# A change to a kernel

A Trainium2 kernel in raw Bass. Each change is traced through the code before it is run; then its result is given, and at the end why.

## The inputs

From the reference program:

~~~python
D_MODEL = 1024
BATCH = 1
SEQ = 512
DEPTH = 1
D_MIX = D_MODEL
EPS = 1e-6
ROPE_THETA = 10000.0
MLA_HEADS = 8
MLA_QK_NOPE = 64
MLA_QK_ROPE = 32
MLA_QK_DIM = MLA_QK_NOPE + MLA_QK_ROPE
MLA_V_DIM = 64
MLA_Q_RANK = 256
MLA_KV_RANK = 128
MLA_WIDTH = MLA_HEADS * MLA_V_DIM
ATTN_BLOCK = 128
RET_HEADS = 8
RET_HEAD_DIM = 64
RET_WIDTH = RET_HEADS * RET_HEAD_DIM
RET_CHUNK = 128
IN_SPLITS = (
    MLA_Q_RANK,
    MLA_KV_RANK,
    MLA_QK_ROPE,
    RET_WIDTH, RET_WIDTH, RET_WIDTH, RET_WIDTH,
)
IN_COLS = sum(IN_SPLITS)
PEER_HEADS = 8
PEER_N_KEYS = 128
PEER_N_EXPERTS = PEER_N_KEYS * PEER_N_KEYS
PEER_KEY_DIM = 256
PEER_HALF = PEER_KEY_DIM // 2
PEER_TOPK = 16
PEER_TOKEN_BLOCK = 128
DEPTH_2 = 2
N_MIXERS = 4
NORM_EPS = 1e-6
HEAD_DIM = 64
NEG_INF = -1e30
POOL_WINDOWS = (2, 4, 8, 16)
POOL_GROUP = D_MODEL // len(POOL_WINDOWS)
DIFF_HEADS = D_MODEL // (2 * HEAD_DIM)
DIFF_SUBLN_EPS = 1e-5
Q_BLOCK = 128
LRU_WIDTH = D_MODEL
LRU_BLOCKS = D_MODEL // HEAD_DIM
def setup_inputs(seed=0):
    out = dict(first_inputs(seed))
    for name, value in second_inputs(seed + 1).items():
        if name != "x":
            out[name + "_2"] = value
    return out
def setup_inputs(seed=0):
    import zlib
    import numpy as np
    out = dict(_drawn_inputs(seed))
    spreads = {}
    factors = {'g_q_norm': 8.0,
     'g_kv_norm': 3.652,
     'g_ret_norm': 11.146,
     'diff_lam_q1_2': 3.364,
     'ffn_conv_b_2': 4.471,
     'g_norm2': 4.142,
     'diff_lam_k2_2': 2.808}
    for name, (base, spread) in spreads.items():
        noise = np.random.default_rng([zlib.crc32(name.encode()), seed]).standard_normal(out[name].shape)
        drawn = base * np.exp(spread * noise) if base else spread * noise
        out[name] = jnp.asarray(drawn.astype(out[name].dtype))
    for name, factor in factors.items():
        out[name] = (out[name] * factor).astype(out[name].dtype)
    return out
~~~

## The kernel

This version passes the check below. Parts that the changes do not touch are left out, as marked.

~~~python
from contextlib import ExitStack
import numpy as np
import concourse.bass as bass
from concourse import mybir
F32 = mybir.dt.float32
F32R = mybir.dt.float32r
I32 = mybir.dt.int32
U32 = mybir.dt.uint32
ACT = mybir.ActivationFunctionType
ALU = mybir.AluOpType
AX = mybir.AxisListType.X
P = 128
D, T = 1024, 512
KT, TT = D // P, T // P
EPS = 1e-6
ROPE_THETA = 10000.0
MLA_H, NOPE, ROPE, MLA_V, Q_RANK = 8, 64, 32, 64, 256
MLA_QK = NOPE + ROPE
RET_H, RET_D = 8, 64
PEER_H, PEER_KEYS, TOPK = 8, 128, 16
N_EXP = PEER_KEYS * PEER_KEYS
DIFF_H, HD = 8, 64
# ... lines 23 to 30 left out
CHUNK, STAGES, SLOTS = 2048, 2, 4
C_LAT, C_KV, C_RQK, C_RG, C_RV = 0, 1, 2, 6, 8
C_UQ, C_UKV, C_OUT, C_QUERY, C_PEER = 10, 11, 12, 16, 24
# ... lines 34 to 47 left out
ONES, IDENT, SWAP64, SWAP96, BLOCKMEAN, CAUSAL, IOTA = range(7)
NTAB = 7
TB = 32
SP = 128
# ... lines 52 to 67 left out
        self.eng, self.sem, self.n = eng, sem, 0
# ... lines 69 to 72 left out
def build(nc, A, O):
    out = O.get("out")
    with ExitStack() as ctx:
        def sb(name, shape, dt=F32, scope=ctx):
            return scope.enter_context(nc.sbuf_tensor("sb_" + name, shape, dt))
        def sem(name):
            return ctx.enter_context(nc.semaphore(name))
        def sems(stage, *names):
            return {n: sem(stage + "_" + n) for n in names}
# ... lines 82 to 84 left out
        stage = [sb(f"stage{i}", [P, CHUNK]) for i in range(STAGES)]
# ... lines 86 to 88 left out
        tab = sb("tab", [P, NTAB, P])
# ... lines 90 to 93 left out
        scr = sb("scr", [P, 9, T])
# ... lines 95 to 100 left out
        sc = small[:, 8:8 + KT]
        ps = ctx.enter_context(nc.psum_tensor("ps", [P, 8, T], F32))
        def col(name, i=0, n=1):
            o, m = VEC[name]
            assert i + n <= m
            return vec[:, o + i:o + i + n]
        with ExitStack() as s1:
            ada = [sb(f"ada{i}", [P, CHUNK], scope=s1) for i in range(4)]
            ada_sum1 = sb("ada_sum1", [P, CHUNK], scope=s1)
# ... lines 110 to 129 stand in the diff
            ga = [sb(f"ga{i}", [P, 2, TD], scope=s4) for i in range(2)]
            rows = [sb(f"rows{i}", [P, D], scope=s4) for i in range(2)]
            tok = sb("tok", [P, D], scope=s4)
# ... lines 133 to 135 left out
            with ExitStack() as s5:
# ... lines 137 to 166 left out
        both = tab[:, IDENT, :] if SLOT_GROUPS == 1 else sinkv[:, 0:SP]
        PAD = 8
# ... lines 169 to 172 left out
        with ExitStack() as s9:
            dqk = sb("dqk", [P, 16, T], scope=s9)
            dv = sb("dv", [P, TT, D], scope=s9)
            rope_d = sb("rope_d", [P, 2, T], scope=s9)
            dsw = sb("dsw", [P, 2, T], scope=s9)
        with ExitStack() as s10:
# ... lines 179 to 185 left out
            lastH, lastL = (sb(n, [P, T], F32R, scope=s10) for n in ("lastH", "lastL"))
        wd = A["w_scratch"]
        gd = A["g_scratch"]
# ... lines 189 to 194 stand in the diff
        w_begun = sem("w_begun")
        s_ada = sems("ada", "silu", "exp", "summed", "cols", "mod")
        s_norm = sems("norm", "diag", "spread", "sq", "sum", "rec", "root", "xr", "t", "hi", "lo")
        NORMS = (("norm1", KT, 1), ("normq", 2, 1), ("normkv", 1, 1), ("norm2", KT, 1), ("final1", KT, 0),
                 ("mix0", KT, 0), ("ffn0", KT, 1), ("mix1", KT, 1), ("ffn1", KT, 1), ("final2", KT, 0))
        NORM_GAIN = {"normq": "g_q", "normkv": "g_kv", "final1": "g_final", "mix0": "mix0", "ffn0": "ffn0",
                     "mix1": "mix1", "ffn1": "ffn1", "final2": "final"}
        COLUMN = ('norm1', 'norm2', 'mix1', 'final2')
        RUNNING = ('norm2', 'ffn1', 'mix1', 'final2')
# ... lines 204 to 210 stand in the diff
            for t in range(TT):
                m = pe.matmul(ps[:, bank + t, 0:weights.shape[1]], sq[:, t * P:(t + 1) * P], weights, start=first,
                              stop=last)
            return m
        FOLDED = ("ffn0", "mix1", "ffn1")
# ... lines 216 to 222 stand in the diff
                if n == name:
                    return at
                if n == "mix0" and what in ("sq", "sum"):
                    continue
                if what in ("rec", "root"):
                    at += 1
                elif what == "xr":
                    at += 0 if n in NORM_GAIN else tiles
                elif what == "t":
                    at += tiles if n in NORM_GAIN and n not in FOLDED else 0
                else:
                    at += tiles * split if what in ("hi", "lo") else tiles
        s_tab = sems("ropetab", "arg", "sin")
        s_turn = sems("turn", "proj", "copied", "perm", "roped")
        s_rp = sems("rproj", "proj", "gate", "value")
        s_rt = sems("ret", "scores", "decayed", "y", "ycopied", "ld0", "ld1", "ld2", "ld3")
        s_rn = sems("retn", "mean", "cent", "sq", "var", "rec", "root", "scaled", "spread", "gexp", "gated", "yn", "hi", "lo")
        s_mr = sems("mrope", "proj", "copied", "perm", "roped", "kr")
        s_mk = sems("mkv", "k", "kcopied", "v", "vcopied")
        s_ma = sems("mla", "scores", "negmax", "exp", "probs", "trans", "pt", "o", "hi", "lo")
        s_wo = sems("wout", "proj", "added")
        s_q = sems("query", "keys", "proj", "copied", "scores", "scopied", "top", "negbest", "gexp", "chosen",
                   "trans", "tcopied")
        s_w = sems("wbuild", "hits", "prod", "copied", "st0", "st1")
        s_u = sems("units", "a", "gelu", "st0", "st1")
        s_g = sems("rows", "tok", "copied", "at", "ld0", "ld1", "ld2", "ld3", "used", "gelu", "out")
        def row_landed(r, i=0, per=0):
            return 16 * (r // 4 + 1) + 4 * per * i
        s_e = sems("peer", "wg0", "wg1", "ga0", "ga1", "wa", "hi", "lo", "o", "added")
        s_p = sems("pool", "win", "proj", "added")
        s_f = sems("ffn", "proj", "conv", "gelu", "act", "hi", "lo", "o", "added")
# ... lines 254 to 260 left out
        def load(sp, c, src, c0=None):
# ... lines 262 to 297 left out
        def three(pe, dst, lh, ll, rh, rl, first, last, begins=False):
# ... lines 299 to 303 left out
        def product(pe, k, dst, cols, nkt, width, rH, rL, done, begins, arriving=None, inside=None):
# ... lines 305 to 328 left out
        def mla_bank(u):
            return (0, 1, 6, 7)[u % 4]
        def mla_row(u):
# ... lines 332 to 337 stand in the diff
            return t % 4
        def pair_columns(m):
            return sinkv[:, 22 - 2 * m:30 - 2 * m]
# ... lines 341 to 344 left out
        def _(sp):
            sp.dma_start(vec[:, :], A["vectors"]).then_inc(ld_const, 16)
            sp.dma_start(tab[:, :, :], A["tables"]).then_inc(ld_const, 16)
            sp.dma_start(xT[:, :, :], A["x_l"]).then_inc(ld_x, 16)
            for k in range(KT - 1):
                if k >= 4:
                    sp.wait_ge(s_ada["summed"], 2 * (k - 3))
                sp.dma_start(ada[k % 4][:, :], A["w_ada_l"][k]).then_inc(ld_ada[k % 4], 16)
            sp.wait_ge(s_ada["summed"], KT)
            for j in range(2):
                half = slice(j * D, (j + 1) * D)
                if j == 1:
                    sp.wait_ge(s_ada["summed"], KT + 2)
                sp.dma_start(ada[3][:, half], A["w_ada_l"][KT - 1][:, half]).then_inc(ld_ada[3 - 2 * j], 16)
# ... lines 359 to 362 left out
                         A["lams"].broadcast_to([P, 4 * HD])).then_inc(ld_const, 16)
            for k in range(8):
# ... lines 365 to 377 stand in the diff
            sp.dma_start(posi[:, :], A["positions_l"][:, T:2 * T].broadcast_to([P, T])).then_inc(ld_const, 16)
            load(sp, C_QUERY, A["w_query_l"][0])
# ... lines 380 to 454 left out
        def _(act):
            def norm(name, src, nkt, shifts=None, dstH=None, dstL=None, ready=None, mod_at=None,
                     late=None, pairs=False, squares=True, squared=None, beside=()):
                s = s_norm
                for k in range(nkt if squares else 0):
                    if ready:
                        act.wait_ge(ready[0], ready[1] + (k // 2 * 2 + 2 if pairs else k + 1))
                    if k >= 2 and name not in RUNNING:
                        act.wait_ge(s["sum"], n_at(name, "sum") + k - 1)
                    act.activation(square(k) if name in RUNNING else scr[:, k % 2, :], src(k),
                                   ACT.Square).then_inc(s["sq"], 1)
                    if name in FOLDED and not late:
                        act.activation(dstH[:, k, :], src(k), ACT.Identity,
                                       scale=col(NORM_GAIN[name], k)).then_inc(s["hi"], 1)
                if late:
                    act.wait_ge(*late)
                    for k in range(nkt):
                        act.activation(dstH[:, k, :], src(k), ACT.Identity,
                                       scale=col(NORM_GAIN[name], k)).then_inc(s["hi"], 1)
                if squared:
                    squared()
                if name == "mix1":
                    for c in beside:
                        split_hi_at(act, c)
                    beside = ()
                if name == "mix1":
                    return
                act.wait_ge(s["rec"], n_at(name, "rec") + 1)
                of, to = (colr[:, 1, :], colr[:, 2, :]) if name in COLUMN else (scr[:, 4, :], scr[:, 3, :])
                act.activation(to, of, ACT.Sqrt).then_inc(s["root"], 1)
                for c in beside:
                    split_hi_at(act, c)
                if mod_at:
                    act.wait_ge(s_ada["mod"], mod_at)
                if name in FOLDED:
                    return
                if name in NORM_GAIN:
                    for k in range(nkt if dstH is not None else 0):
                        act.wait_ge(s["t"], n_at(name, "t") + k + 1)
                        act.activation(dstH[:, k, :], norm_out(k), ACT.Copy).then_inc(s["hi"], 1)
                    return
                for k in range(nkt):
                    act.wait_ge(s["xr"], n_at(name, "xr") + k + 1)
                    act.activation(dstH[:, k, :], square(k), ACT.Identity, bias=shifts(k)).then_inc(s["hi"], 1)
            def rope_tables(n, tabs):
                for q in range(2):
                    act.wait_ge(s_tab["arg"], 2 * n + q + 1)
                    act.activation(tabs(q), tabs(q), ACT.Sin).then_inc(s_tab["sin"], 1)
            act.wait_ge(ld_const, 32)
            act.activation(sc1[:, :], col("c", 0, 8), ACT.Exp, scale=-1.0).then_inc(s_ada["exp"], 1)
            act.wait_ge(ld_x, 16)
            norm("norm1", lambda k: xT[:, k, :], KT, lambda k: mod[:, k:k + 1],
# ... lines 507 to 509 left out
            def load_decay(h):
                if h >= 4:
                    act.wait_ge(s_rt["decayed"], 2 * TT * (h // 2 - 1))
                act.dma_start(decay4[h % 4], A["decays"][h]).then_inc(s_rt[f"ld{h % 4}"], 16)
            act.wait_ge(s_norm["lo"], n_at("norm1", "lo") + KT)
            load_decay(0)
            load_decay(1)
            for t in range(4):
                n = P if t < 3 else MLA_QK
                act.wait_ge(s_turn["proj"], t + 1)
# ... lines 520 to 525 stand in the diff
                if t >= 2:
                    act.wait_ge(s_turn["roped"], 8 * late + t - 1)
                for q in range(4):
                    src, dst = slice(32 * (q ^ 1), 32 * (q ^ 1) + 32), slice(32 * q, 32 * q + 32)
                    op = act.activation(swapped(t, late)[dst, :], ps[src, bank, :], ACT.Copy)
                op.then_inc(s_turn["perm"], 1)
            for t in range(8):
                if t % 2 == 0:
                    split_hi_at(act, C_RQK + t // 2 + 2)
# ... lines 535 to 557 stand in the diff
                    load_decay(2 * m + 5)
# ... lines 559 to 564 stand in the diff
                act.wait_ge(s_rn["cent"], b + 1)
                act.activation(qk[:, 4 + 2 * b:6 + 2 * b, :], qk[:, 2 * b:2 * b + 2, :], ACT.Square
                               ).then_inc(s_rn["sq"], 1)
            act.wait_ge(s_rn["rec"], 1)
            act.activation(scr[0:RET_H, 3, :], scr[0:RET_H, 2, :], ACT.Sqrt).then_inc(s_rn["root"], 1)
# ... lines 570 to 585 stand in the diff
                h, qt = u // TT, u % TT
                act.wait_ge(s_ma["trans"], u + 1)
                if u >= TT:
                    act.wait_ge(s_ma["o"], u - TT + 1)
                act.activation(scr[:, 2:2 + qt + 1, qt * P:(qt + 1) * P],
                               ps[:, 2 + u % 2, 0:(qt + 1) * P].rearrange("p (k n) -> p k n", n=P),
                               ACT.Copy).then_inc(s_ma["pt"], 1)
                if qt == 0 and h >= 1 and h % 2 == 0:
                    mla_hi(h // 2 - 1)
            def mla_hi(m):
                act.wait_ge(s_ma["o"], 2 * TT * (m + 1))
                act.activation(hH[:, m, :], ps[:, 4 + m % 2, :], ACT.Copy).then_inc(s_ma["hi"], 1)
            for u in range(MLA_H * TT):
# ... lines 599 to 604 left out
                act.activation(scr[:, mla_row(u), 0:n], ps[:, mla_bank(u), 0:n], ACT.Exp, bias=stats[:, 1, u:u + 1],
                               scale=MLA_QK ** -0.5, accum_out=stats[:, 2, u:u + 1]).then_inc(s_ma["exp"], 1)
# ... lines 607 to 610 left out
            def out_squares(name, c, at):
                split_hi_at(act, c + 2)
                split_hi_at(act, c + 3)
                for k in range(KT):
                    act.wait_ge(s_wo["added"], at + k + 1)
                    act.activation(square(k), xT[:, k, :], ACT.Square).then_inc(s_norm["sq"], 1)
# ... lines 617 to 817 left out
        def _(dve):
# ... lines 819 to 825 left out
            def refine(var, first, tmp, root):
                chain(dve.tensor_tensor(tmp, var, first, ALU.mult))
                chain(dve.scalar_tensor_tensor(tmp, tmp, -0.5, first, ALU.mult, ALU.mult))
                chain(dve.scalar_tensor_tensor(root, tmp, 1.5, first, ALU.add, ALU.mult))
# ... lines 830 to 852 left out
                dve.tensor_tensor(square(0), square(0), square(k), ALU.add).then_inc(s_norm["sum"], 1)
# ... lines 854 to 861 left out
            def norm(name, src, nkt, dst=None, dstL=None, dstH=None, gains=None, shifts=None):
                s = s_norm
                if name in FOLDED:
                    for k in range(nkt):
                        folded_low(name, src, k, dstL, dstH)
                    norm_root(name, nkt)
                    return
                norm_root(name, nkt)
                root = ps[:, column_banks(name)[1], :] if name in COLUMN else scr[:, 6, :]
                if name in COLUMN:
                    dve.wait_ge(s["spread"], {"norm1": 1, "norm2": 2, "final2": 6}[name])
                if name in NORM_GAIN:
                    for k in range(nkt):
                        if dst is None and k >= 4:
                            dve.wait_ge(s["lo"], n_at(name, "lo") + k - 3)
                        dve.scalar_tensor_tensor(norm_out(k) if dst is None else dst(k), src(k),
                                                 col(NORM_GAIN[name], k), root, ALU.mult,
                                                 ALU.mult).then_inc(s["t"], 1)
                    return
                scale_rows(name, src, range(nkt), gains, dstL, dstH, shifts)
            def scale_row(name, src, k, gains):
                root = ps[:, column_banks(name)[1], :]
# ... lines 884 to 898 left out
            def rope_args(n, tabs, positions, inv, temps=(5, 6), parts=(0, 1)):
                two_pi = 2.0 * np.pi
                hi = float(np.float32(6.28125))
                mid = float(np.float32(two_pi - hi))
                mid = float((np.float32(mid).view(np.uint32) & np.uint32(0xFFFFF000)).view(np.float32))
                lo = float(np.float32(two_pi - hi - mid))
# ... lines 905 to 918 left out
            def rope_sign(n, tabs, sign):
                dve.wait_ge(s_tab["sin"], 2 * n + 2)
                chain(dve.tensor_scalar(tabs(1), tabs(1), sign, None, ALU.mult))
# ... lines 922 to 943 left out
            for k in range(KT):
                if k % 2 == 0:
                    dve.wait_ge(ld_ada[k // 2], 16)
                ada_part(k, ada_sum1[:, D:2 * D], k + 1, k == 0)
            for k in range(1, KT):
                if k < KT - 1 and (k % 2 == 0 or k == 1):
                    dve.wait_ge(ld_ada[k // 2], 32)
                if k == KT - 1:
                    dve.wait_ge(ld_ada[1], 48)
# ... lines 953 to 955 left out
                if k == 3:
                    dve.wait_ge(s_ada["cols"], 1)
                    dve.tensor_tensor(mod[:, 8:16], ps[:, 1, 0:8], col("b_ada", 8, 8), ALU.add).then_inc(s_ada["mod"], 1)
                    dve.wait_ge(s_ada["mod"], 1)
                    gain(gain1, mod[:, 8:16], "g_norm1")
            norm1 = ("norm1", lambda k: xT[:, k, :])
            dve.wait_ge(s_ada["mod"], 2)
# ... lines 963 to 965 left out
            dve.wait_ge(s_ada["cols"], 2)
            chain(dve.tensor_tensor(mod[:, 0:8], ps[:, 2, 0:8], col("b_ada", 0, 8), ALU.add))
            split_lo_at(dve, 0)
            dve.wait_ge(s_ada["cols"], 3)
            dve.tensor_tensor(mod[:, 0:8], ps[:, 0, 0:8], mod[:, 0:8], ALU.add).then_inc(s_ada["mod"], 1)
            dve.wait_ge(s_ada["mod"], 3)
# ... lines 972 to 974 left out
            dve.wait_ge(ld_const, 64)
            dve.wait_ge(s_norm["lo"], n_at("norm1", "lo") + KT)
# ... lines 977 to 982 stand in the diff
                dve.wait_ge(s_turn["copied"], 4 + t + 1)
# ... lines 984 to 1018 stand in the diff
                if w >= 2:
                    dve.wait_ge(s_rt["y"], 2 * (w - 1))
                for half in range(2):
                    h = 2 * m + half
                    dve.wait_ge(s_rt["scores"], 2 * w + half + 1)
# ... lines 1024 to 1030 stand in the diff
                    dve.tensor_tensor(rg[:, 2 * b:2 * b + 2, :], rg[:, 2 * b:2 * b + 2, :], gate,
                                      ALU.mult).then_inc(s_rn["gated"], 1)
            dve.wait_ge(s_ada["cols"], 7)
            dve.tensor_tensor(mod[:, 16:48], ps[:, 3, 16:48], col("b_ada", 16, 32), ALU.add).then_inc(s_ada["mod"], 1)
            dve.wait_ge(s_ada["mod"], 4)
            gain(gain2, mod[:, 32:40], "g_norm2")
            for b in range(2):
                y = qk[:, 2 * b:2 * b + 2, :]
                dve.wait_ge(s_rn["mean"], 2 * b + 2)
                dve.tensor_tensor(y, y, ps[:, 6 * b:6 * b + 2, :], ALU.subtract).then_inc(s_rn["cent"], 1)
            chain(dve.tensor_copy(decay[0][0:RET_H, :].rearrange("p (h n) -> p h n", n=RET_D),
                                  tab[0:RET_H, IDENT, 0:RET_H].unsqueeze(2).broadcast_to([RET_H, RET_H, RET_D])))
            for m in range(4):
                dve.wait_ge(s_rn["sq"], m // 2 + 1)
                op = dve.scalar_tensor_tensor(qk[:, m, :], qk[:, m, :], col("g_ret", m), rg[:, m, :], ALU.mult, ALU.mult)
            chain(op)
            var, recip, root, scale = (scr[0:RET_H, q, :] for q in (1, 2, 3, 4))
            dve.wait_ge(s_rn["var"], 1)
            chain(dve.tensor_scalar(var, ps[0:RET_H, 2, :], EPS, None, ALU.add))
            dve.reciprocal(recip, var).then_inc(s_rn["rec"], 1)
            dve.wait_ge(s_rn["root"], 1)
            chain(dve.tensor_tensor(scale, var, root, ALU.mult))
            chain(dve.scalar_tensor_tensor(scale, scale, -0.5, root, ALU.mult, ALU.mult))
            dve.scalar_tensor_tensor(scale, scale, 1.5, root, ALU.add, ALU.mult).then_inc(s_rn["scaled"], 1)
            for m in range(4):
                dve.wait_ge(s_rn["spread"], m + 1)
                dve.tensor_tensor(qk[:, m, :], qk[:, m, :], ps[:, (0, 1, 6, 7)[m], :], ALU.mult).then_inc(s_rn["yn"], 1)
            mla_tabs = lambda q: scr[:, 7 + q, :]
            dve.wait_ge(s_mr["perm"], 1)
# ... lines 1060 to 1070 stand in the diff
                dve.wait_ge(s_mr["kr"], MLA_H + 1)
                dve.tensor_copy(lat[:, tt, :], ps[:, 4 + tt % 2, :]).then_inc(s_mk["vcopied"], 1)
            split_lo_at(dve, C_OUT + 1)
            def mla_probs(u):
                n = (u % TT + 1) * P
                dve.wait_ge(s_ma["exp"], u + 1)
                chain(dve.reciprocal(stats[:, 3, u:u + 1], stats[:, 2, u:u + 1]))
# ... lines 1078 to 1081 left out
            def mla_low(m):
                dve.wait_ge(s_ma["hi"], m + 1)
                dve.tensor_tensor(hL[:, m, :], ps[:, 4 + m % 2, :], hH[:, m, :], ALU.subtract).then_inc(s_ma["lo"], 1)
# ... lines 1085 to 1343 left out
            for g, w in enumerate(WINDOWS):
# ... lines 1345 to 1354 left out
                total, h0 = a[:, :, PAD:PAD + T], h2[:, :, PAD:PAD + T]
                chain(dve.scalar_tensor_tensor(window(g), total, 1.0 / w, h0, ALU.mult, ALU.subtract))
                rec = edges(recips[:, g:g + 1, :]).broadcast_to([P, 2, 2, PAD])
# ... lines 1358 to 1446 left out
            root = ps[:, column_banks("mix1")[1], :].unsqueeze(1).broadcast_to([P, 2, T])
# ... lines 1448 to 1493 left out
            var, recip, root, scale = (scr[0:DIFF_H, q, :] for q in (2, 0, 1, 4))
            dve.wait_ge(s_dn["sum"], 1)
            dve.wait_ge(s_dn["eps"], 1)
            chain(dve.scalar_tensor_tensor(var, ps[0:DIFF_H, 0, :], 1.0 / P, scr[0:DIFF_H, 5, :], ALU.mult, ALU.add))
            dve.reciprocal(recip, var).then_inc(s_dn["rec"], 1)
            dve.wait_ge(s_dn["root"], 1)
# ... lines 1500 to 1503 left out
            for h in range(DIFF_H):
                dve.wait_ge(s_dn["spread"], h + 1)
                dve.scalar_tensor_tensor(dqk[:, h, :], dqk[:, h, :], col("subln"), ps[:, h % 4, :], ALU.mult,
                                         ALU.mult).then_inc(s_dn["yn"], 1)
            for k in range(4):
                split_lo_at(dve, C_WO + k + 2)
                for j in range(2):
# ... lines 1511 to 1513 left out
                    if t >= 2:
                        running_sum("ffn1", t - 1)
            running_sum("ffn1", KT - 1)
            dve.wait_ge(s_wo["added"], KT + KT)
            norm("ffn1", lambda k: xT[:, k, :], KT, dstL=hL, dstH=hH)
            ffn_vector(1, C_FFN2)
            last_adds(1, lambda d: running_sum("final2", d) if d >= 1 else None)
            norm("final2", lambda k: xT[:, k, :], KT, dst=lambda k: xT[:, k, :])
        @block.gpsimd
        def _(pool):
            def norm_low(name, nkt, dstH, dstL, src=None):
                for k in range(nkt):
# ... lines 1526 to 1536 stand in the diff
                    pool.wait_ge(s_g["used"], r - 3)
                pool.indirect_dma_start(rows[r % 4][:, :], None, A["u_rows" if r < ROUNDS else "v_rows"],
                                        bass.IndirectOffsetOnAxis(ap=row_at[:, r % ROUNDS:r % ROUNDS + 1], axis=0)
                                        ).then_inc(s_g[f"ld{r % 4}"], 16)
            for h in range(DIFF_H):
                pool.wait_ge(s_dn["hi"], h + 1)
                pool.tensor_tensor(hL[:, h, :], dqk[:, h, :], hH[:, h, :], ALU.subtract).then_inc(s_dn["lo"], 1)
        @block.tensor
        def _(pe):
            def norm(name, nkt):
                s = s_norm
                if name in RUNNING:
                    pe.wait_ge(s["sum"], n_at(name, "sum") + nkt - 1)
                    if name == "mix1":
                        for t in range(TT):
                            m = pe.matmul(ps[:, 0, t:t + 1], square(0)[:, t * P:(t + 1) * P], tab[:, ONES, 0:1],
                                          start=True, stop=True)
                    elif name in COLUMN:
                        m = token_sums(pe, column_banks(name)[0], square(0), tab[:, ONES, 0:1], True, True)
                    else:
                        m = pe.matmul(ps[:, norm_bank(name), :], tab[:, ONES, :], square(0), start=True, stop=True)
                    m.then_inc(s["sum"], 1)
                    return
                for k in range(nkt):
                    pe.wait_ge(s["sq"], n_at(name, "sq") + k + 1)
                    if name in COLUMN:
                        token_sums(pe, column_banks(name)[0], scr[:, k % 2, :], tab[:, ONES, 0:1], k == 0, k == nkt - 1
                                   ).then_inc(s["sum"], 1)
                        continue
                    pe.matmul(ps[:, norm_bank(name), :], tab[:, ONES, :], scr[:, k % 2, :], start=k == 0,
                              stop=k == nkt - 1).then_inc(s["sum"], 1)
# ... lines 1568 to 1574 left out
            def pair(k, dsts, done, arriving):
                wh = wH[k % SLOTS][:, :].rearrange("p (k n) -> p k n", k=KT)
                wl = wL[k % SLOTS][:, :].rearrange("p (k n) -> p k n", k=KT)
                for q in range(KT):
                    pe.wait_ge(*arriving(q))
                    for j in range(2):
                        cols = slice(j * P, (j + 1) * P)
# ... lines 1582 to 1587 left out
            def mod_cols(bank, first, weights, n):
                for f in range(n):
                    m = pe.matmul(ps[:, bank, first + f:first + f + 1], weights[:, f * P:(f + 1) * P],
                                  tab[:, ONES, 0:1], start=True, stop=True)
                m.then_inc(s_ada["cols"], 1)
            pe.wait_ge(ld_const, 32)
            norm("norm1", KT)
            pe.wait_ge(s_ada["summed"], KT)
            mod_cols(1, 0, ada_sum1[:, D:2 * D], KT)
            pe.wait_ge(ld_ada[0], 32)
            for f in range(KT):
                m = pe.matmul(ps[:, 2, f:f + 1], ada[0][:, f * P:(f + 1) * P], sc[:, 0:1], start=True, stop=True)
            m.then_inc(s_ada["cols"], 1)
            spread_root("norm1", scr[:, 6, :], 6, 1)
            pe.wait_ge(s_ada["summed"], ADA1)
            mod_cols(0, 0, ada_sum1[:, 0:D], KT)
            pe.wait_ge(s_ada["mod"], 3)
            for t in range(4):
                if t % 2 == 0:
                    chunk(C_LAT + t // 2)
                if t < 2:
                    if t == 0:
                        pair(C_LAT, (ps[:, 0, :], ps[:, 1, :]), s_turn["proj"], halves_of("norm1"))
                else:
                    n = P if t == 2 else MLA_QK
                    product(pe, C_KV, ps[0:n, t, :], slice((t - 2) * P, (t - 2) * P + n), KT, 224, hH, hL,
                            s_turn["proj"], t == 2)
            for t in range(8):
                if t % 2 == 0:
                    chunk(C_RQK + t // 2)
                if t >= 4:
                    pe.wait_ge(s_turn["perm"], t - 3)
# ... lines 1620 to 1626 stand in the diff
                if t >= 2:
                    pe.wait_ge(s_rp["gate"], t - 1)
# ... lines 1629 to 1635 stand in the diff
                    chunk(c)
                if j >= 2:
                    pe.wait_ge(s_rp["value"], j - 1)
# ... lines 1639 to 1645 left out
            pe.wait_ge(s_turn["roped"], 8)
            pe.wait_ge(s_rp["gate"], 4)
            pe.wait_ge(s_rp["value"], 8)
            def ret_y(w):
# ... lines 1650 to 1652 left out
                    pe.wait_ge(s_rt["ycopied"], m - 1)
                for half in range(2):
                    h, rows = 2 * m + half, slice(half * RET_D, (half + 1) * RET_D)
# ... lines 1656 to 1664 stand in the diff
                    pe.wait_ge(s_rt["decayed"], 2 * (w - 1))
                for half in range(2):
# ... lines 1667 to 1678 stand in the diff
                          stop=True).then_inc(s_rn["mean"], 1)
            for m in range(4):
                pe.wait_ge(s_rn["sq"], m // 2 + 1)
                last = pe.matmul(ps[0:RET_H, 2, :], pair_columns(m), qk[:, 4 + m, :], start=m == 0, stop=m == 3)
            last.then_inc(s_rn["var"], 1)
            pe.wait_ge(s_rn["scaled"], 1)
            for m in range(4):
                pe.matmul(ps[:, (0, 1, 6, 7)[m], :], pair_rows(m), scr[0:RET_H, 4, :], start=True,
                          stop=True).then_inc(s_rn["spread"], 1)
            pe.wait_ge(s_turn["copied"], 4)
            pe.wait_ge(s_rn["rec"], 1)
            pe.matmul(ps[0:MLA_QK, 2, :], tab[0:MLA_QK, SWAP96, 0:MLA_QK], lat[0:MLA_QK, 3, :], start=True,
                      stop=True).then_inc(s_mr["perm"], 1)
            pe.wait_ge(s_norm["lo"], n_at("normkv", "lo") + 1)
            chunk(C_UQ)
            for h in range(MLA_H + 1):
# ... lines 1695 to 1700 stand in the diff
                    pe.wait_ge(s_mr["copied"], h)
                    if h == 2:
                        pe.wait_ge(s_mr["kr"], 1)
                    if h >= 3:
                        pe.wait_ge(s_mr["roped"], h - 2)
                    pe.matmul(ps[0:MLA_QK, 2 + h % 2, :], tab[0:MLA_QK, SWAP96, 0:MLA_QK], qh[0:MLA_QK, h - 1, :],
                              start=True, stop=True).then_inc(s_mr["perm"], 1)
            chunk(C_UKV)
            for h in range(MLA_H):
                if h >= 2:
                    pe.wait_ge(s_mk["kcopied"], h - 1)
                product(pe, C_UKV, ps[:, h % 2, :], slice(h * P, (h + 1) * P), 1, MLA_H * P, kvH, kvL, s_mk["k"],
# ... lines 1713 to 1715 left out
            for tt in range(TT):
# ... lines 1717 to 1719 left out
                dst = ps[:, 4 + tt % 2, :].rearrange("p (h n) -> p h n", n=MLA_V)
                three(pe, dst, kvH[:, 0, rows], kvL[:, 0, rows], vh, vl, True, True).then_inc(s_mk["v"], 1)
            pe.wait_ge(s_mr["roped"], MLA_H)
            pe.wait_ge(s_mr["kr"], MLA_H + 1)
            pe.wait_ge(s_mk["kcopied"], MLA_H)
# ... lines 1725 to 1791 left out
            for k in range(KT):
                for g in range(SLOT_GROUPS):
                    dst = ps[g * SP:(g + 1) * SP, 6 + k // 4, k % 4 * P:(k % 4 + 1) * P]
# ... lines 1795 to 1891 left out
            def ffn_pe(l, c, s0, i=0, has_a=True, has_o=True, up=None, down=None):
# ... lines 1893 to 1904 left out
                if has_o:
# ... lines 1906 to 1909 left out
                    for d in range(KT):
                        if s0 > 1 or d >= 4:
                            pe.wait_ge(s["added"], f_at(l, "added") + KT * (s0 - 1) + d - 3 + 2 * KT * i)
                        cols = slice(d * P, (d + 1) * P)
                        three(pe, ps[:, 4 + d % 4, :], wH[k % SLOTS][:, cols], wL[k % SLOTS][:, cols], faH[par][:, :],
                              faL[par][:, :], True, True, d == 0).then_inc(s["o"], 1)
            def last_downs(l, c):
# ... lines 1917 to 1921 left out
                for n, d in steps:
# ... lines 1923 to 1930 left out
                    cols = slice(d * P, (d + 1) * P)
# ... lines 1932 to 2039 left out
def constants():
# ... lines 2041 to 2046 left out
    sign96 = np.where((p - NOPE) % 32 < 16, -1, 1).astype(np.float32)
# ... lines 2048 to 2068 left out
def layout(inputs):
    g = {k: np.asarray(v) for k, v in inputs.items()}
    def cols(v):
# ... lines 2072 to 2139 left out
~~~

## The check

Each version is built for the chip and then run in the instruction-level simulator with its race detector on. The run must end, and the outputs must be finite and agree with the reference within bounds. A version can fail by a data race, a semaphore race, a deadlock, NaN or inf, wrong values, a read of memory that it has not written, or a refusal by the build. The simulator fills memory that was never written with NaN and refuses most reads of bytes that still belong to an earlier tile. The race detector takes semaphore waits and drains, with what follows from them, as order. Queue order serves between TensorE's matmuls and transposes, except in the row-tile case below; on another engine it does not order a compute instruction's write after an earlier compute instruction's read, whatever the distance. It also counts as data races, when nothing orders them, two engines on one PSUM bank and 32-partition quadrant, reads included; two matmuls from different row tiles of one tiling mode into one bank and quadrant; and two Pool instructions in which different Q7 cores both read or both write the same 16 partitions, the cores being counted from each operand's start partition. A wait on an engine's compute instruction covers its earlier compute instructions. Most reads of SBUF or PSUM bytes last written under another tensor's name are refused, padding included.

## Change 1, to the kernel above

~~~diff
--- before.py
+++ after.py
@@ -110,20 +110,23 @@
             sc1 = sb("sc1", [P, KT], scope=s1)
         lat_scope = ExitStack()
         lat = sb("lat", [P, 4, T], scope=lat_scope)
+        with ExitStack() as sa:
+            late = [sb(f"late{i}", [P, D], scope=sa) for i in range(2)]
+            ada_sum = [sb("ada_sum3", [P, D], scope=sa)]
+        qnH = sb("qnH", [P, 2, T], F32R, scope=lat_scope)
+        qnL = sb("qnL", [P, 2, T], F32R, scope=lat_scope)
+        kvH = sb("kvH", [P, 1, T], F32R, scope=lat_scope)
+        kvL = sb("kvL", [P, 1, T], F32R, scope=lat_scope)
         with ExitStack() as s2:
             qk = sb("qk", [P, 8, T], scope=s2)
             rv = sb("rv", [P, TT, RET_H * RET_D], scope=s2)
             rg = sb("rg", [P, 4, T], scope=s2)
             rope_r = sb("rope_r", [P, 2, T], scope=s2)
             decay = [sb(f"decay{i}", [P, T], scope=s2) for i in range(2)]
-            ada_sum = [sb(f"ada_sum{i + 2}", [P, D], scope=s2) for i in range(2)]
+            ada_sum = [sb("ada_sum2", [P, D], scope=s2)] + ada_sum
         with ExitStack() as s3:
-            qnH = sb("qnH", [P, 2, T], F32R, scope=s3)
-            qnL = sb("qnL", [P, 2, T], F32R, scope=s3)
-            kvH = sb("kvH", [P, 1, T], F32R, scope=s3)
-            kvL = sb("kvL", [P, 1, T], F32R, scope=s3)
+            kh = sb("kh", [P, MLA_H, T], scope=s3)
             qh = sb("qh", [P, MLA_H, T], scope=s3)
-            kh = sb("kh", [P, MLA_H, T], scope=s3)
         lat_scope.close()
         with ExitStack() as s4:
             fromsel = sb("fromsel", [P, 3, TD], scope=s4)
@@ -189,6 +192,7 @@
         ld_const = sem("ld_const")
         ld_x = sem("ld_x")
         ld_ada = [sem(f"ld_ada{i}") for i in range(4)]
+        ld_late = [sem(f"ld_late{i}") for i in range(2)]
         ld_stage = [sem(f"ld_stage{i}") for i in range(STAGES)]
         w_hi = sem("w_hi")
         w_split = sem("w_split")
@@ -204,7 +208,7 @@
         def square(k):
             return scr[:, (5, 0, 1, 2, 3, 4, 7, 8)[k], :]
         ADA1 = 2 * KT - 1
-        ADA_LANDED = (2, 3)
+        LATE = 4 * KT
         def column_banks(name):
             return {"final2": (0, 1), "mix1": (0, 1)}.get(name, (4, 6))
         def token_sums(pe, bank, sq, weights, first, last):
@@ -216,7 +220,7 @@
         def norm_out(k):
             return scr[:, (7, 8, 0, 1)[k % 4], :]
         def norm_bank(name):
-            return 3 if name in ("mix1", "ffn1") else 0 if name in ("final1", "final2") else 7
+            return 6 if name == "normkv" else 3 if name in ("mix1", "ffn1") else 0 if name in ("final1", "final2") else 7
         def n_at(name, what):
             at = 0
             for n, tiles, split in NORMS:
@@ -332,6 +336,8 @@
             return (0, 1, 6, 7)[u % 4]
         def swapped(t, late):
             return dsw[:, t % 2, :] if late else scr[:, 3 + t % 2, :]
+        def latent_square(k):
+            return scr[:, (1, 2, 7)[k], :]
         def turn_bank(t, late):
             if late:
                 return 4 + t if t < 4 else (t + 2) % 4
@@ -365,13 +371,6 @@
                 load(sp, 2 + k, A["w_ret_l"][k])
             load(sp, C_UQ, A["w_uq_l"])
             load(sp, C_UKV, A["w_ukv_l"])
-            for r in range(16):
-                if r < 2:
-                    sp.wait_ge(w_split, C_UQ + r + 1)
-                else:
-                    sp.wait_ge(s_ada["summed"], ADA1 + 2 * (r - 1))
-                sp.dma_start(stage[r % 2][:, :], A["w_ada_l"][KT + r]).then_inc(ld_ada[r % 2], 16)
-            sp.wait_ge(s_ada["summed"], ADA1 + 32)
             for k in range(4):
                 load(sp, C_OUT + k, A["w_out_l"][k])
             sp.wait_ge(s_tab["arg"], 3)
@@ -520,6 +519,9 @@
                 act.activation(lat[0:n, t, :], ps[0:n, t, :], ACT.Copy).then_inc(s_turn["copied"], 1)
                 if t == 1:
                     split_hi_at(act, 3)
+            act.wait_ge(s_turn["copied"], 4)
+            for k in range(3):
+                act.activation(latent_square(k), lat[:, k, :], ACT.Square).then_inc(s_norm["sq"], 1)
             rope_tables(0, lambda q: rope_r[:, q, :])
             def swap_halves(t, late):
                 bank = turn_bank(t, late)
@@ -535,23 +537,29 @@
                 act.wait_ge(s_turn["proj"], 4 + t + 1)
                 act.activation(qk[:, t, :], ps[:, turn_bank(t, False), :], ACT.Copy).then_inc(s_turn["copied"], 1)
                 swap_halves(t, False)
-            act.wait_ge(s_turn["roped"], 8)
-            load_decay(2)
-            load_decay(3)
-            act.wait_ge(s_turn["copied"], 4)
-            norm("normq", lambda k: lat[:, k, :], 2)
+                if t == 6:
+                    for q in range(2):
+                        act.wait_ge(s_norm["rec"], n_at("normq", "rec") + q + 1)
+                        act.activation(scr[:, 7 + q, :], scr[:, 7 + q, :], ACT.Sqrt).then_inc(s_norm["root"], 1)
             for t in range(4):
                 if t % 2 == 0:
                     split_hi_at(act, C_RG + t // 2 + 2)
                 act.wait_ge(s_rp["proj"], t + 1)
                 act.activation(rg[:, t, :], ps[:, t % 2, :], ACT.Copy).then_inc(s_rp["gate"], 1)
-            norm("normkv", lambda k: lat[:, 2, :], 1, squared=lambda: rope_tables(1, lambda q: scr[:, 7 + q, :]))
+                if t == 1:
+                    act.wait_ge(s_turn["roped"], 8)
+                    load_decay(2)
+                    load_decay(3)
+            rope_tables(1, lambda q: scr[:, 7 + q, :])
             split_hi_at(act, C_RV + 2)
             split_hi_at(act, C_RV + 3)
             act.wait_ge(s_rp["gate"], 4)
             act.wait_ge(s_norm["t"], n_at("normkv", "t") + 1)
             act.wait_ge(s_rp["proj"], 12)
             act.activation(gate, rg[:, 0:2, :], ACT.Sigmoid).then_inc(s_rn["gexp"], 1)
+            act.wait_ge(s_ada["summed"], ADA1 + LATE)
+            for k in range(2):
+                act.activation(qnH[:, k, :], lat[:, k, :], ACT.Copy).then_inc(s_norm["hi"], 1)
             for m in range(4):
                 if m < 2:
                     load_decay(2 * m + 4)
@@ -559,6 +567,8 @@
                 act.wait_ge(s_rt["y"], 2 * TT * (m + 1))
                 act.activation(qk[:, m, :], ps[:, 4 + m % 2, :], ACT.Copy).then_inc(s_rt["ycopied"], 1)
                 if m == 0:
+                    act.wait_ge(s_ada["cols"], 7)
+                    act.activation(kvH[:, 0, :], lat[:, 2, :], ACT.Copy).then_inc(s_norm["hi"], 1)
                     act.wait_ge(s_rn["gated"], 1)
                     act.activation(gate, rg[:, 2:4, :], ACT.Sigmoid).then_inc(s_rn["gexp"], 1)
             for b in range(2):
@@ -570,16 +580,14 @@
             for m in range(4):
                 act.wait_ge(s_rn["yn"], m + 1)
                 act.activation(hH[:, 4 + m, :], qk[:, m, :], ACT.Copy).then_inc(s_rn["hi"], 1)
-            act.wait_ge(s_rn["lo"], 4)
-            for k in range(2):
-                act.activation(qnH[:, k, :], lat[:, k, :], ACT.Copy).then_inc(s_norm["hi"], 1)
-            act.activation(kvH[:, 0, :], lat[:, 2, :], ACT.Copy).then_inc(s_norm["hi"], 1)
             for h in range(MLA_H):
                 act.wait_ge(s_mr["proj"], h + 1)
                 act.activation(qh[0:MLA_QK, h, :], ps[0:MLA_QK, h % 2, :], ACT.Copy).then_inc(s_mr["copied"], 1)
             split_hi_at(act, C_OUT)
             for h in range(MLA_H):
                 act.wait_ge(s_mk["k"], h + 1)
+                if h == 0:
+                    act.wait_ge(s_rn["lo"], 4)
                 act.activation(kh[0:NOPE, h, :], ps[0:NOPE, h % 2, :], ACT.Copy).then_inc(s_mk["kcopied"], 1)
             split_hi_at(act, C_OUT + 1)
             def mla_pt(u):
@@ -977,6 +985,18 @@
             rope_args(0, lambda q: rope_r[:, q, :], posi[:, :], col("inv64"))
             split_lo_at(dve, 3)
             rope_sign(0, lambda q: rope_r[:, q, :], col("sign64"))
+            def late_sum(n):
+                g, k = n // KT, n % KT
+                dve.wait_ge(ld_late[n % 2], 16 * (n // 2 + 1))
+                if g >= 2 and k == 0:
+                    dve.wait_ge(s_ada["cols"], g + 2)
+                total, w = ada_sum[g % 2][:, :], late[n % 2][:, :]
+                if k == 0:
+                    op = dve.tensor_scalar(total, w, sc[:, 0:1], None, ALU.mult)
+                else:
+                    op = dve.scalar_tensor_tensor(total, w, sc[:, k:k + 1], total, ALU.mult, ALU.add)
+                op.then_inc(s_ada["summed"], 1)
+                dve.wait_ge(s_ada["summed"], ADA1 + n + 1)
             for t in range(8):
                 if t % 2 == 0:
                     split_lo_at(dve, C_RQK + t // 2 + 2)
@@ -984,35 +1004,37 @@
                 dve.wait_ge(s_turn["perm"], t + 1)
                 rope(qk[:, t, :], swapped(t, False), lambda q: rope_r[:, q, :], P, s_turn["roped"])
                 dve.wait_ge(s_turn["roped"], t + 1)
-            norm("normq", lambda k: lat[:, k, :], 2, dst=lambda k: lat[:, k, :])
+                late_sum(t)
+                if t == 3:
+                    dve.wait_ge(s_norm["sum"], n_at("normkv", "sum") + 1)
+                    for q, (name, nkt) in enumerate((("normq", 2), ("normkv", 1))):
+                        op = dve.tensor_scalar(scr[:, 1 + q, :], ps[:, norm_bank(name), :], 1.0 / (nkt * P), EPS,
+                                               ALU.mult, ALU.add)
+                    chain(op)
+                    for q in range(2):
+                        dve.reciprocal(scr[:, 7 + q, :], scr[:, 1 + q, :]).then_inc(s_norm["rec"], 1)
             split_lo_at(dve, C_RG + 2)
+            dve.wait_ge(s_norm["root"], n_at("normkv", "root") + 1)
+            for name, k0, k1, q in (("normq", 0, 2, 0), ("normkv", 2, 3, 1)):
+                refine(scr[:, 1 + q, :], scr[:, 7 + q, :], scr[:, 5, :], scr[:, 6, :])
+                for k in range(k0, k1):
+                    dve.scalar_tensor_tensor(lat[:, k, :], lat[:, k, :], col(NORM_GAIN[name], k - k0), scr[:, 6, :],
+                                             ALU.mult, ALU.mult).then_inc(s_norm["t"], 1)
             split_lo_at(dve, C_RG + 3)
+            for n in range(8, 16):
+                late_sum(n)
             rope_args(1, lambda q: scr[:, 7 + q, :], posi[:, :], col("inv96"))
-            norm("normkv", lambda k: lat[:, 2, :], 1, dst=lambda k: lat[:, 2, :])
-            rope_sign(1, lambda q: scr[:, 7 + q, :], col("sign96"))
             chain(dve.memset(sinkv[:, 16:30], 0.0))
             chain(dve.tensor_copy(sinkv[:, 22:24], tab[:, BLOCKMEAN, 0:P:RET_D]))
             for j in range(8):
                 c, tt = j // TT, j % TT
                 dve.wait_ge(s_rp["proj"], 4 + j + 1)
                 dve.tensor_copy(rv[:, tt, c * 256:(c + 1) * 256], ps[:, 4 + j % 2, 0:256]).then_inc(s_rp["value"], 1)
+                late_sum(16 + 2 * j)
+                late_sum(17 + 2 * j)
+            rope_sign(1, lambda q: scr[:, 7 + q, :], col("sign96"))
             split_lo_at(dve, C_RV + 2)
             split_lo_at(dve, C_RV + 3)
-            def ada_chunk(r):
-                dve.wait_ge(ld_ada[r % 2], 16 * (ADA_LANDED[r % 2] + r // 2 + 1))
-                if r % 4 == 0 and r >= 8:
-                    dve.wait_ge(s_ada["cols"], r // 4 + 2)
-                total = ada_sum[r // 4 % 2]
-                for j in range(2):
-                    k = 2 * (r % 4) + j
-                    w = stage[r % 2][:, j * D:(j + 1) * D]
-                    if k == 0:
-                        op = dve.tensor_scalar(total[:, :], w, sc[:, 0:1], None, ALU.mult)
-                    else:
-                        op = dve.scalar_tensor_tensor(total[:, :], w, sc[:, k:k + 1], total[:, :], ALU.mult,
-                                                      ALU.add)
-                    op.then_inc(s_ada["summed"], 1)
-                    dve.wait_ge(s_ada["summed"], ADA1 + 2 * r + j + 1)
             for w in range(RET_H // 2 * TT):
                 m, J = w // TT, w % TT
                 n = T - P * J
@@ -1024,7 +1046,6 @@
                     dve.wait_ge(s_rt[f"ld{h % 4}"], 16 * (h // 4 + 1))
                     dve.tensor_tensor(scr[:, 1 + 2 * (w % 2) + half, 0:n], ps[:, ret_bank(w, half), 0:n],
                                       decay4[h % 4][:, 0:n], ALU.mult).then_inc(s_rt["decayed"], 1)
-                ada_chunk(w)
                 if w in (4, 8):
                     b = w // 4 - 1
                     dve.wait_ge(s_rn["gexp"], b + 1)
@@ -1060,11 +1081,12 @@
             rope(lat[0:MLA_QK, 3, :], ps[0:MLA_QK, 2, :], mla_tabs, MLA_QK, s_mr["kr"])
             dve.wait_ge(s_mr["kr"], 1)
             for h in range(MLA_H):
-                dve.tensor_copy(kh[NOPE:MLA_QK, h, :], lat[NOPE:MLA_QK, 3, :]).then_inc(s_mr["kr"], 1)
-            for h in range(MLA_H):
                 dve.wait_ge(s_mr["perm"], h + 2)
                 rope(qh[0:MLA_QK, h, :], ps[0:MLA_QK, 2 + (h + 1) % 2, :], mla_tabs, MLA_QK, s_mr["roped"])
                 dve.wait_ge(s_mr["roped"], h + 1)
+            dve.wait_ge(s_rn["lo"], 4)
+            for h in range(MLA_H):
+                dve.tensor_copy(kh[NOPE:MLA_QK, h, :], lat[NOPE:MLA_QK, 3, :]).then_inc(s_mr["kr"], 1)
             split_lo_at(dve, C_OUT)
             for tt in range(TT):
                 dve.wait_ge(s_mk["v"], tt + 1)
@@ -1526,11 +1548,15 @@
                     pool.wait_ge(s_norm["hi"], n_at(name, "hi") + k + 1)
                     pool.tensor_tensor(dstL[:, k, :], norm_out(k) if src is None else src(k), dstH[:, k, :],
                                        ALU.subtract).then_inc(s_norm["lo"], 1)
+            for n in range(LATE):
+                pool.wait_ge(s_ada["summed"], ADA1 + max(0, n - 1))
+                pool.dma_start(late[n % 2][:, :], A["w_ada_l"][KT + n // 2][:, n % 2 * D:(n % 2 + 1) * D]
+                               ).then_inc(ld_late[n % 2], 16)
+            norm_low("normq", 2, qnH, qnL, lambda k: lat[:, k, :])
+            norm_low("normkv", 1, kvH, kvL, lambda k: lat[:, 2, :])
             for m in range(4):
                 pool.wait_ge(s_rn["hi"], m + 1)
                 pool.tensor_tensor(hL[:, 4 + m, :], qk[:, m, :], hH[:, 4 + m, :], ALU.subtract).then_inc(s_rn["lo"], 1)
-            norm_low("normq", 2, qnH, qnL, lambda k: lat[:, k, :])
-            norm_low("normkv", 1, kvH, kvL, lambda k: lat[:, 2, :])
             pool.wait_ge(s_g["at"], 1)
             for r in range(2 * ROUNDS):
                 if r >= 4:
@@ -1620,7 +1646,14 @@
                 else:
                     pe.wait_ge(s_turn["copied"], t + 1)
                 tile(C_RQK + t // 2, t % 2, ps[:, turn_bank(t, False), :], s_turn["proj"])
-            norm("normq", 2)
+                if t == 1:
+                    for k in range(3):
+                        pe.wait_ge(s_norm["sq"], n_at("normq", "sq") + k + 1)
+                        pe.matmul(ps[:, norm_bank("normq" if k < 2 else "normkv"), :], tab[:, ONES, :],
+                                  latent_square(k), start=k != 1, stop=k != 0).then_inc(s_norm["sum"], 1)
+            def late_mod(g):
+                pe.wait_ge(s_ada["summed"], ADA1 + 8 * (g + 1))
+                mod_cols(3, 16 + 8 * g, ada_sum[g % 2], 8)
             for t in range(4):
                 if t % 2 == 0:
                     chunk(C_RG + t // 2)
@@ -1629,7 +1662,10 @@
                 else:
                     pe.wait_ge(s_turn["perm"], 4 + t + 1)
                 tile(C_RG + t // 2, t % 2, ps[:, t % 2, :], s_rp["proj"])
-            norm("normkv", 1)
+                if t == 1:
+                    pe.wait_ge(s_turn["perm"], 8)
+                    late_mod(0)
+            late_mod(1)
             for j in range(8):
                 c, tt = C_RV + j // TT, j % TT
                 if tt == 0:
@@ -1656,9 +1692,6 @@
                     pe.matmul(ps[rows, 4 + m % 2, J * P:T], rv[:, J, h * RET_D:(h + 1) * RET_D],
                               scr[:, 1 + 2 * (w % 2) + half, 0:T - J * P], start=J == 0,
                               stop=J == TT - 1).then_inc(s_rt["y"], 1)
-            def late_mod(g):
-                pe.wait_ge(s_ada["summed"], ADA1 + 8 * (g + 1))
-                mod_cols(3, 16 + 8 * g, ada_sum[g % 2], 8)
             for w in range(RET_H // 2 * TT):
                 m, J = w // TT, w % TT
                 if w >= 2:
@@ -1667,12 +1700,11 @@
                     rows = slice(half * RET_D, (half + 1) * RET_D)
                     pe.matmul(ps[:, ret_bank(w, half), 0:T - J * P], qk[rows, 4 + m, J * P:(J + 1) * P],
                               qk[rows, m, J * P:T], start=True, stop=True).then_inc(s_rt["scores"], 1)
-                if w >= 6 and w % 4 == 2:
-                    late_mod((w - 6) // 4)
+                if w in (1, 3):
+                    late_mod(2 + w // 2)
                 if w >= 1:
                     ret_y(w - 1)
             ret_y(RET_H // 2 * TT - 1)
-            late_mod(3)
             for m in range(4):
                 pe.wait_ge(s_rt["ycopied"], m + 1)
                 pe.matmul(ps[:, (0, 1, 6, 7)[m], :], tab[:, BLOCKMEAN, :], qk[:, m, :], start=True,
@@ -1695,6 +1727,8 @@
                 if h < MLA_H:
                     if h >= 2:
                         pe.wait_ge(s_mr["copied"], h - 1)
+                    else:
+                        pe.wait_ge(s_rn["yn"], h + 1)
                     product(pe, C_UQ, ps[0:MLA_QK, h % 2, :], slice(h * MLA_QK, (h + 1) * MLA_QK), 2,
                             MLA_H * MLA_QK, qnH, qnL, s_mr["proj"], h == 0)
                 if h >= 1:
~~~

### Trace

1. The hunks in order.
- Allocation: `late0/1` (4 KiB each) and `ada_sum3` go in a closed scope `sa`. `qnH, qnL, kvH, kvL` move to `lat_scope`. `kh` and `qh` swap.
- `ld_late` is new; `LATE = 32` replaces `ADA_LANDED`; normkv's bank becomes 6; `latent_square` is scr 1, 2, 7.
- SP loses the late ada loads into `stage`.
- ACT: latent squares move before `rope_tables(0)`, two Sqrt come at t == 6, and `qnH`/`kvH` copies, decay loads and the `s_rn["lo"]` wait move.
- DVE: `late_sum`, joint norms, `rope_args(1)` and the `kr` copies move; `ada_chunk` goes.
- Pool: 32 DMAs, and `norm_low` comes earlier.
- PE: joint sums, earlier `late_mod`, new `yn` waits.

2. Layout, in KiB from the base that s1 and `lat` share. s1 holds ada0..3 at 0-32, `ada_sum1` at 32-40, then `sc1`. Now `lat` is 0-8, late0 8-12, late1 12-16, ada_sum3 16-20. After `sa` closes, qnH is 8-12, qnL 12-16, kvH 16-18, kvL 18-20. s2 has qk 20-36, rv 36-44, rg 44-52, rope_r 52-56, decay 56-60, ada_sum2 60-64. s3 has kh 20-36 and qh 36-52. The s2 peak grows from 56 to 64. The sizes of s4, s5, s10 and several base tensors are left out, so no total can be formed.

3. Late DMAs: do they overwrite live ada1? `pool.wait_ge(s_ada["summed"], ADA1 + max(0, n - 1))` makes n = 0 and 1 wait for 15, when all first-stage sums are complete. PE reads only ada0 directly. For n = 2 the wait is 16, meaning `late_sum(0)` has finished with late0; n = 31 waits 45, which `late_sum(29)` sets. Each `ld_late` semaphore has one DMA in flight: n = 2 expects 32, n = 31 expects 256. The Trainium skill asks for a semaphore per in-flight slot, and that holds.

4. Indices: n = 2r+j gives row `KT + n//2`, group n//8 and k = n%8, matching the removed chunk code. The last row is 23, as before.

5. Sum buffers. g = 2 waits cols 4 and g = 3 waits cols 5. Three earlier increments plus `late_mod(0)` and `late_mod(1)` make 4 and 5. Could that deadlock? `late_mod(0)` needs perm 8 and sums through n = 7, made in the rope loop. `late_mod(1)` needs n = 15, made before the value loop. `late_sum(16)` is at j = 0 and `late_sum(24)` at j = 4, after both can run. `late_mod(2)` and `late_mod(3)` at w = 1, 3 need sums DVE makes by j = 7. No cycle.

6. Bank 3. Can late_mod(0) hit ACT reading query tiles? turn_bank is t % 4, so tile 7 uses bank 3; `pe.wait_ge(s_turn["perm"], 8)` follows its copy and swap. Gates use banks 0-1 and values 4-5. `ret_bank` is left out, but bank 3 results already had to survive scores from w = 7 to 15, so a periodic choice excludes bank 3. DVE reads them after cols 7, ahead of `scaled`, which PE awaits before bank 3 is reused for MLA.

7. Latent norms. ACT adds sq 9, 10, 11 after norm1's lo; PE waits these and sets sum 9, 10, 11; DVE waits 11. Start/stop is (True, False), (False, True), (True, True), with bank 7 for the first two and bank 6 for the third, so the zero regions are distinct. Bank 6's earlier norm1 spread was consumed before lo. DVE overwrites scr 1, 2, 7 only after PE has read them. Rec 2 and 3 trigger the in-place Sqrt; root 3 releases `refine`.

8. Is scr 6 overwritten while normq's scaling reads it? The second `refine` starts with a chained write to scr 5, and the wait on it covers the earlier scalings before scr 6 changes. The body of `chain` is left out; its uses rest on waiting for its operation. Before `rope_args(1)` takes temps 5 and 6, `late_sum(8..15)` waits on its own later DVE instructions, covering normkv's scaling. DVE's refine reads of scr 7/8 are covered likewise.

9. Gate. `rope_args(1)` now follows the normkv `t` increment, so that wait alone no longer covers its temps. ACT's preceding `rope_tables(1, ...)` waits arg 3 and 4, from `rope_args(1)`; DVE's late sums do not need ACT at that point. Order with `rope_args(1)` is kept whatever scr rows `gate` names.

10. ACT's t == 6 Sqrt needs DVE's t == 3 work, which needs PE's t == 1 sums, which need squares issued before the ACT query loop. This closes without a cycle. Whether hidden `rope` uses a temporary in scr 1, 2 or 7 is not visible.

11. New aliases. qnH is written after `s_ada["summed"]` reaches ADA1+32, so late0 is dead. Pool's qnL waits for that hi, so late1 is dead too. kvH waits cols 7, after PE's last ada_sum3 read at late_mod(3); kvL waits kvH. All have fresh writes under their new names before PE waits normkv's lo.

12. qh over rv/rg: PE projects after `scaled`, after DVE has read rg and PE has finished rv. ACT waits `proj`, so its writes are ordered. kh over qk: both ACT's first kh write and DVE's copies wait `s_rn["lo"]` 4, which covers Pool's last qk read and ACT's copies behind hi. The `kr` copies come before `vcopied` overwrites lat row 3.

13. Moving qnH earlier removes the old indirect guard on banks 0/1. The new `pe.wait_ge(s_rn["yn"], h + 1)` waits for DVE's read of bank h before the projection. At h = 2 the `copied` wait takes over. Bank 2 retains the `rec` wait. No collision remains there.

14. SP's removed waits guarded the stage reuse by and after the ada loads; those loads are gone too. Weight loads keep their own helper, whose body is left out. Operands are legal: Pool touches SBUF only, DVE has one PSUM input in the variance operation, and the ada matmul slices keep their shapes.

15. No fault follows from the printed lines. The riskiest new access is kvH over ada_sum3, closed by `act.wait_ge(s_ada["cols"], 7)`. The remaining risks are the 8 KiB larger s2 peak and the hidden `rope` temporaries. The forecast is a pass.

Verdict before the run: it passes the check (chance of passing: 77 in 100).

### Result

The version passed the check. It also gave the right result on a Trainium2 chip.

## Why change 1 passed

A near version failed with a data race:

~~~text
PsumBankConflict: PSUM bank conflict (core 0): DVE READ(ps) and the earlier PE WRITE(ps) both use PSUM bank 0, partitions 0-31, and nothing orders them: the earlier instruction is PE instruction #751 and engine DVE is only synchronized with PE instructions through #741.
Prior Instruction I-9900 :  PE Matmult out=[dt.float32@ps_set:[[4096, 96], [1, 512]]] in=[dt.float32r@sb_qnH_set+512:[[1024, 128], [1, 512]], dt.float32r@sb_wH2_set+768:[[2048, 128], [1, 96]]] start_tensor_calc=False stop_tensor_calc=True tile_size=(128, 128) tile_position=(0, 0)  update:S[mrope_proj]++1
[cut]
~~~

From that version to this one:

~~~diff
--- before.py
+++ after.py
@@ -126,6 +126,6 @@
             ada_sum = [sb("ada_sum2", [P, D], scope=s2)] + ada_sum
         with ExitStack() as s3:
+            kh = sb("kh", [P, MLA_H, T], scope=s3)
             qh = sb("qh", [P, MLA_H, T], scope=s3)
-            kh = sb("kh", [P, MLA_H, T], scope=s3)
         lat_scope.close()
         with ExitStack() as s4:
@@ -587,4 +587,6 @@
             for h in range(MLA_H):
                 act.wait_ge(s_mk["k"], h + 1)
+                if h == 0:
+                    act.wait_ge(s_rn["lo"], 4)
                 act.activation(kh[0:NOPE, h, :], ps[0:NOPE, h % 2, :], ACT.Copy).then_inc(s_mk["kcopied"], 1)
             split_hi_at(act, C_OUT + 1)
@@ -1080,9 +1082,10 @@
             dve.wait_ge(s_mr["kr"], 1)
             for h in range(MLA_H):
-                dve.tensor_copy(kh[NOPE:MLA_QK, h, :], lat[NOPE:MLA_QK, 3, :]).then_inc(s_mr["kr"], 1)
-            for h in range(MLA_H):
                 dve.wait_ge(s_mr["perm"], h + 2)
                 rope(qh[0:MLA_QK, h, :], ps[0:MLA_QK, 2 + (h + 1) % 2, :], mla_tabs, MLA_QK, s_mr["roped"])
                 dve.wait_ge(s_mr["roped"], h + 1)
+            dve.wait_ge(s_rn["lo"], 4)
+            for h in range(MLA_H):
+                dve.tensor_copy(kh[NOPE:MLA_QK, h, :], lat[NOPE:MLA_QK, 3, :]).then_inc(s_mr["kr"], 1)
             split_lo_at(dve, C_OUT)
             for tt in range(TT):
@@ -1725,4 +1728,6 @@
                     if h >= 2:
                         pe.wait_ge(s_mr["copied"], h - 1)
+                    else:
+                        pe.wait_ge(s_rn["yn"], h + 1)
                     product(pe, C_UQ, ps[0:MLA_QK, h % 2, :], slice(h * MLA_QK, (h + 1) * MLA_QK), 2,
                             MLA_H * MLA_QK, qnH, qnL, s_mr["proj"], h == 0)
~~~

The weakest place is PSUM banks 0 and 1 at the start of the MLA query projection. DVE reads the retention spread there with `ps[:, (0, 1, 6, 7)[m], :]`, and PE then writes `ps[0:MLA_QK, h % 2, :]`.

In the kernel before the change, ACT waited for `act.wait_ge(s_rn["lo"], 4)` before it made `qnH` and `kvH`. PE's wait on normkv's `lo` therefore followed all four `yn` multiplies. The change makes `qnH` and `kvH` early, so that chain no longer orders them.

Now `pe.wait_ge(s_rn["yn"], h + 1)` does. `yn` 1 covers bank 0 and `yn` 2 covers bank 1, and from h = 2 the `copied` wait serves.

The near version differs there by the missing `else`. Its message names PE #751, writing 96 partitions of bank 0 from `qnH` with an increment of `mrope_proj`. Offsets 512 and 768 with columns 0 to 95 fit the second k-tile at h = 0. The DVE instruction is not named; it is likely the m = 0 `yn` read.

The deciding rule, in the message and in the Trainium skill's PSUM page, is that two engines on one bank and quadrant need an order, reads included. The page gives a hardware error for a real collision. The near version on a chip: not run.

The trace in hindsight. The forecast was right. Step 13 decided it: it saw that the early `qnH` "removes the old indirect guard on banks 0/1" and closed both banks with the new `yn` wait. 

Step 6's "a periodic choice excludes bank 3" rested on an inference about the left-out `ret_bank`. Step 8 rested on the left-out `chain`, and step 10 left the temporaries of `rope` open. The pass settles for the checker, on the version run, that the larger s2 fits, that bank 3 has no conflict and that those temporaries do not race. The chip result was right as well.

To carry over. When a matmul's operands are made earlier, check whether their old readiness wait also kept its output PSUM banks from an earlier reader on another engine, and whether a direct wait per bank replaces it.
